# A change to a kernel

A Trainium2 kernel in raw Bass. Each change is traced through the code before it is run; then its result is given, and at the end why.

## The inputs

From the reference program:

~~~python
D_MODEL = 1024
BATCH = 1
SEQ = 1024
DEPTH = 1
DEC_BATCH = 8
DEC_SEQ = 1
PAST_LEN = 2048
PAGE_SIZE = 128
NSA_HEADS = 8
NSA_KV_HEADS = 2
NSA_GROUP = NSA_HEADS // NSA_KV_HEADS
HEAD_DIM = 64
ROPE_DIM = HEAD_DIM // 4
ROPE_THETA = 500000.0
CMP_BLOCK = 32
CMP_STRIDE = 16
SEL_BLOCK = 64
SEL_TOPN = 16
WINDOW = 512
Q_BLOCK = 128
FORCE_BONUS = 1000.0
N_NSA_ROWS = 4
DN_HEADS = 4
DN_HEAD_DIM = 128
DN_WIDTH = DN_HEADS * DN_HEAD_DIM
DN_CONV = 4
DN_CHUNK = 64
N_GROUPS = 4
EXPERTS_PER_GROUP = 8
N_EXPERTS = N_GROUPS * EXPERTS_PER_GROUP
TOP_K = 2
D_EXPERT = 512
MOE_BLOCK = 128
EPS = 1e-6
NSA_Q_COLS = NSA_HEADS * HEAD_DIM
NSA_KV_COLS = NSA_KV_HEADS * HEAD_DIM
SPLIT_SIZES = (NSA_Q_COLS,) + (NSA_KV_COLS,) * 6 + (NSA_HEADS * 3, 3 * DN_WIDTH, DN_HEADS, DN_HEADS, DN_WIDTH, D_MODEL, D_MODEL)
IN_COLS = sum(SPLIT_SIZES)
kernel_name = 'hybrid_nsa_gdn_hmoe_step'
~~~

The reference program's inputs, by name, type and shape:

~~~text
x_prompt: float32 [1, 1024, 1024]
x_sample: float32 [8, 1, 1024]
cache_nsa: float32 [1, 160, 128, 4, 2, 64]
page_table: int32 [8, 16]
state_win: float32 [1, 8, 512, 2, 2, 64]
state_dn_conv: float32 [1, 8, 3, 1536]
state_dn_S: float32 [1, 8, 4, 128, 128]
norm_mix: float32 [1, 1024]
w_in: float32 [1, 1024, 5408]
q_norm: float32 [1, 64]
k_norm: float32 [1, 3, 64]
cmp_pos: float32 [1, 2, 32, 64]
w_cmp: float32 [1, 2, 32, 64, 64]
dn_conv_w: float32 [1, 4, 1536]
dn_A_log: float32 [1, 4]
dn_dt_bias: float32 [1, 4]
dn_norm: float32 [1, 128]
w_proj_a: float32 [1, 512, 1024]
w_proj_b: float32 [1, 512, 1024]
w_out: float32 [1, 1024, 1024]
norm_ffn: float32 [1, 1024]
w_router_g: float32 [1, 1024, 4]
b_router_g: float32 [1, 4]
w_router_e: float32 [1, 1024, 32]
b_router_e: float32 [1, 32]
w_gate: float32 [1, 32, 1024, 512]
w_up: float32 [1, 32, 1024, 512]
w_down: float32 [1, 32, 512, 1024]
~~~

## The kernel

This version passes the check below. Parts that the changes do not touch are left out, as marked.

~~~python
from contextlib import ExitStack
import numpy as np
import concourse.bass as bass
from concourse import mybir
BF16 = mybir.dt.bfloat16
F32 = mybir.dt.float32
I32 = mybir.dt.int32
ALU = mybir.AluOpType
ACT = mybir.ActivationFunctionType
AX = mybir.AxisListType
P = 128
D = 1024
KD = D // P
# ... lines 14 to 16 left out
NT = TP // P
# ... lines 18 to 21 left out
NH, NKV, HD = 8, 2, 64
ROT = 8
DH, DD = 4, 128
DW = DH * DD
NE, NG, EPG = 32, 4, 8
# ... lines 27 to 35 left out
FIXED = 3
# ... lines 37 to 58 left out
RAB, RZ, RW = 1304, 1312, 1824
def constants():
    cols, where, at = [], {}, 0
# ... lines 62 to 115 left out
    def at(self, name, offset, shape, dt=F32):
        self.n += 1
        return self.nc.alloc_sbuf_tensor_at(f"{name}_{self.n}", shape, dt, offset=offset)
# ... lines 119 to 132 left out
        self.L, self.start, self.end = L, start, end
# ... lines 134 to 143 left out
A_R = A_OB + DH * TT * 4
A_RS = A_R + NT * RW * 4
A_DN = A_RS + RW * 4
A_OA = A_DN + 12 * TT * 4
# ... lines 148 to 153 left out
A_PIECE = A_R + 128
# ... lines 155 to 157 left out
def keep_awake(nc, C, bank, n):
    for i in range(n):
        nc.tensor.matmul(bank[:, 0:256], C["ident"], C["wide"], start=True, stop=True)
# ... lines 161 to 167 left out
def block_project(nc, L, PS, C, constants_in, table, x_p, x_s, norm_gain, w_in, hT, R, Rs, dnT, state_conv, conv_w, A_log, dt_bias, q_norm, k_norm, state_win, ab_p, ab_s,
# ... lines 169 to 172 left out
    with ctx:
        sem = L.signals.named("p_")
# ... lines 175 to 184 left out
        N = Region(L, A_DN, A_OA)
# ... lines 186 to 190 left out
        F = Region(L, A_FREE, A_END - 512)
# ... lines 192 to 196 left out
        gain = F("q_gain", [P, 3, HD])
# ... lines 198 to 207 left out
        for c, (pieces, at) in enumerate(loads):
# ... lines 209 to 242 left out
        def _(sp):
# ... lines 244 to 269 left out
            sp.dma_start(gain[:, 2, :], k_norm[1].unsqueeze(0).to_broadcast([P, HD])).then_inc(gain_loaded, 16)
# ... lines 271 to 284 left out
        def _(pe):
# ... lines 286 to 288 left out
                    ins = nc.tensor.transpose(PS[4][:, c * NR:(c + 1) * NR], rows[0:NR, c * P:(c + 1) * P], C["ident"][0:NR, 0:NR])
# ... lines 290 to 296 left out
                    ins = nc.tensor.transpose(PS[7][0:3 + TS, x * P:(x + 1) * P], dnT[:, 4 * j + x, TP - 3:TT], C["ident"])
# ... lines 298 to 302 left out
                    ins = nc.tensor.matmul(PS[4][0:n, 8 * t + c:8 * t + c + 1], acc[:, c % 2, t * P:t * P + n], C["ones"][:, 0:1], start=True, stop=True)
# ... lines 304 to 315 left out
                        ins = nc.tensor.transpose(out[:, t * P:(t + 1) * P], rn[:, k:k + 1].to_broadcast([P, P]), C["ident"])
                else:
                    ins = nc.tensor.transpose(out[:, 0:TS], rn[0:TS, 64 + c:65 + c].to_broadcast([TS, P]), C["ident"][0:TS, 0:TS])
                ins.then_inc(bcast_done, 1)
            def turn(t):
                pe.wait_ge(xn_ready, t + 1)
                if t >= 2:
                    pe.wait_ge(ht_done, t - 1)
                n = sizes[t]
                for k in range(KD):
                    ins = nc.tensor.transpose(PS[4 + 2 * (t % 2) + k // 4][:, (k % 4) * P:(k % 4) * P + n],
                                              xn[0:n, t % 2, k * P:(k + 1) * P], C["ident"][0:n, 0:n])
                ins.then_inc(turned, 1)
# ... lines 329 to 423 left out
        def _(pool):
            pool.wait_ge(head_loaded, 16)
            for t, n in enumerate(sizes):
                pool.wait_ge(squares_done, t + 1)
                pool.tensor_scalar(rms[0:n, t:t + 1], rms[0:n, t:t + 1], 1.0 / D, EPS, ALU.mult, ALU.add).then_inc(msq_done, 1)
# ... lines 429 to 456 left out
        def _(dve):
# ... lines 458 to 555 left out
            nc.vector.tensor_scalar(gain[:, 0, :], gain[:, 0, :], HD ** -0.5, None, ALU.mult).then_inc(gain_ready, 1)
# ... lines 557 to 574 left out
def block_delta(nc, L, PS, C, dnT, ab, S_out, s_stored):
    ctx = ExitStack()
    with ctx:
        sem = L.signals.named("g_")
        gsum_done, gcol_ready, rows_tp, grow_done, kk_done, qk_done = map(sem, ("gsum", "gcol", "rows_tp", "grow", "kk", "qk"))
# ... lines 580 to 592 left out
        B, A, low = ([t(f"{n}{i}", C4) for i in range(2)] for n in ("B", "A", "A_low"))
# ... lines 594 to 626 left out
                    ins = nc.tensor.transpose(PS[7][:, hs[h]], gcol[c % 2][:, h:h + 1].to_broadcast([P, P]), C["ident"])
# ... lines 628 to 635 left out
                    nc.tensor.transpose(PS[0][:, hs[h]], dnT[:, 4 + h, tok(c)], C["ident"])
                for h in heads:
                    ins = nc.tensor.transpose(PS[1][:, hs[h]], dnT[:, 8 + h, tok(c)], C["ident"])
# ... lines 639 to 747 left out
        def _(pool):
            def mask(c, l):
                if NL * c + l >= 2:
                    pool.wait_ge(w_done[1], NL * c + l - 1)
                nc.gpsimd.tensor_tensor(B[l % 2][:, :, :], bc64(C[f"level{LV[l]}"]), A[c % 2][:, :, :], ALU.mult).then_inc(mask_done, 1)
            def start(c):
# ... lines 754 to 756 left out
                nc.gpsimd.tensor_tensor(Bf[:, :, :], bc64(C["level1"]), A[c % 2][:, :, :], ALU.mult).then_inc(first_mask, 1)
# ... lines 758 to 782 left out
        def _(dve):
# ... lines 784 to 799 left out
            def coefficients(c):
# ... lines 801 to 806 left out
                nc.vector.tensor_tensor(A[i][dn, :, :], D1[dn, :, 64:P], beta(dn), ALU.mult).then_inc(a_ready, 1)
# ... lines 808 to 923 left out
def block_gate_compress(nc, L, PS, C, state_S, ab_s, S_out, s_stored, dnT, R, Rs, dn_norm, obT, gates_p, gates_s, qT, kT, cmp_pos, w_cmp, cpos, kv_cmp):
    ctx = ExitStack()
    with ctx:
        sem = L.signals.named("h_")
        gain_loaded, silu_done, zg_done, sq_done, ss_done, mean_done, r_done, y_done, y_tp_done, ob_act, ob_dve, dve_step = map(
            sem, ("gain", "silu", "zg", "sq", "ss", "mean", "r", "y", "y_tp", "ob_act", "ob_dve", "dve_step"))
        qk_tp_done, q_copied, k_copied = map(sem, ("qk_tp", "q_copied", "k_copied"))
# ... lines 931 to 937 left out
        T = Region(L, A_FREE, A_OS + 2048)
        sq, gain = T("h_sq", [P, 2, DH, P]), T("h_gain", [P, P])
# ... lines 940 to 947 left out
        tiles = [(dnT[:, 8:12, c * P:(c + 1) * P], R[:, c, RZ:RW].rearrange("p (h n) -> p h n", h=DH)) for c in range(NT)]
# ... lines 949 to 954 left out
        def _(sp):
# ... lines 956 to 963 left out
            sp.dma_start(gain[:, :], dn_norm.unsqueeze(0).to_broadcast([P, P])).then_inc(gain_loaded, 16)
# ... lines 965 to 1001 left out
        def _(pool):
# ... lines 1003 to 1009 left out
            for c, (o, z) in enumerate(tiles):
                pool.wait_ge(silu_done, c + 1)
                nc.gpsimd.tensor_tensor(z, z, gain[:, :].unsqueeze(1).to_broadcast([P, DH, P]), ALU.mult).then_inc(zg_done, 1)
            pool.wait_ge(silu_done, NT + 1)
            nc.gpsimd.tensor_tensor(zs[:, :], zs[:, :], gain[:, :], ALU.mult).then_inc(zg_done, 1)
# ... lines 1015 to 1017 left out
        def _(dve):
# ... lines 1019 to 1030 left out
            nc.vector.tensor_tensor(twin[:, :], C["ident"][:, 0:64], C["ident"][:, 64:P], ALU.add).then_inc(twin_ready, 1)
# ... lines 1032 to 1086 left out
        def _(pe):
            for x in range(2 * DH):
                ins = nc.tensor.transpose(PS[6][:, x * TS:(x + 1) * TS], ab_s[0:TS, 0, x:x + 1].to_broadcast([TS, P]), C["ident"][0:TS, 0:TS])
            ins.then_inc(row_done, 1)
            for c, n, x in cases:
# ... lines 1092 to 1094 left out
                    ins = nc.tensor.transpose(PS[2 * (c % 2)][:, j * P:j * P + n], x[:, j * P:(j + 1) * P], C["ident"][0:n, 0:n])
# ... lines 1096 to 1099 left out
                    ins = nc.tensor.transpose(PS[2 * (c % 2) + 1][:, j * P:j * P + n], x[:, at:at + P], C["ident"][0:n, 0:n])
                ins.then_inc(qk_tp_done, 1)
                if c == 1:
                    pe.wait_ge(pos_loaded, 16)
                    nc.tensor.transpose(PS[7][0:64, 0:64], pos[:, :], C["ident"][0:64, 0:64]).then_inc(pos_tp, 1)
# ... lines 1105 to 1111 left out
                    ins = nc.tensor.matmul(out, bv[:, h, b:b + 1].to_broadcast([P, P]), C["ident"], start=False, stop=True)
# ... lines 1113 to 1141 left out
            def turn(c):
                pe.wait_ge(y_done, c + 1)
                if c >= 4:
                    pe.wait_ge((ob_act, ob_dve)[c % 2], (c - 4) // 2 + 1)
                for h in range(DH):
                    ins = nc.tensor.transpose(turned[c % 4][:, h * P:(h + 1) * P], tiles[c][1][:, h, :], C["ident"])
                ins.then_inc(y_tp_done, 1)
# ... lines 1149 to 1162 left out
            nc.tensor.transpose(PS[3][:, 0:P], zs[:, :], C["ident"]).then_inc(y_tp_done, 1)
# ... lines 1164 to 1169 left out
def block_cmp_norm(nc, L, PS, C, k_gain, n, B, kc, kcT, base, end, bank=0, values=None):
    ctx = ExitStack()
    with ctx:
        sem = L.signals.named(f"r{B}_")
        loaded, mean_done, r_done, k_ready, tp_done, copied, dve_step = map(sem, ("loaded", "mean", "r", "k_ready", "tp", "copied", "dve_step"))
        T = Region(L, base, end)
        gain = T("r_gain", [P, HD])
# ... lines 1177 to 1182 left out
        def _(sp):
            sp.dma_start(gain[:, :], k_gain.unsqueeze(0).to_broadcast([P, HD])).then_inc(loaded, 16)
# ... lines 1185 to 1195 left out
        def _(dve):
# ... lines 1197 to 1213 left out
            for s in range(B):
                dve.wait_ge(tp_done, s + 1)
                nc.vector.tensor_copy(kcT[:, s, 0:n], PS[bank + s % 2][:, 0:n]).then_inc(copied, 1)
        @block.tensor
        def _(pe):
            pe.wait_ge(k_ready, 1)
            for s in range(B):
                if s >= 2:
                    pe.wait_ge(copied, s - 1)
                nc.tensor.transpose(PS[bank + s % 2][:, 0:n], kc[:, s, :], C["ident"][0:n, 0:n]).then_inc(tp_done, 1)
def block_attend_prompt(nc, L, PS, C, qT, kT, kcT, kv_cmp, R, gates, oaT):
# ... lines 1225 to 1227 left out
    with ctx:
        sem = L.signals.named("a_")
        masks_ready, spread_ready, s_done, max_done, exp_done, sc_ready, tp_done, act_pt, dve_pt, pv_done, fin_done, o_done, dve_step, pool_step = map(
            sem, ("masks", "spread", "s", "max", "exp", "sc", "tp", "act_pt", "dve_pt", "pv", "fin", "o", "dve_step", "pool_step"))
        T = Region(L, A_MID - 2 * TT * 4, A_OA)
# ... lines 1233 to 1261 left out
        def at(i, branch, k):
            return (CMP, SEL + k * P, WINB + (k - window(i)) * P)[branch]
# ... lines 1264 to 1287 left out
        def _(pe):
            def score(u, k):
# ... lines 1290 to 1292 left out
                for piece in seg[k]:
# ... lines 1294 to 1296 left out
                    for part in piece:
                        branch, a, k0, tiles, col = part
# ... lines 1299 to 1317 left out
            def turn(f):
                u, k, n, quad = stream[f]
                i, j = units[u]
                if f >= 2:
                    pe.wait_ge(act_pt if on_act[f - 2] else dve_pt, copied[f - 2])
                bank = PS[4 + f % 2]
                if quad is None:
                    pe.wait_ge(spread_ready, u + 1)
                    for b in range(3):
                        ins = nc.tensor.transpose(bank[:, b * P:(b + 1) * P], spread[:, b * P:(b + 1) * P], C["ident"])
                else:
                    pe.wait_ge(exp_done, piece_base[u] + len(pieces(i)[0]) if k == 0 else piece_base[u + 1])
                    for x, (branch, g, at, keys, kt) in enumerate(quad):
                        ins = nc.tensor.transpose(bank[0:keys, x * P:(x + 1) * P], Pb[u % 2][:, g, at:at + keys], C["ident"])
                ins.then_inc(tp_done, 1)
# ... lines 1333 to 1361 left out
        def copy_quad(engine, f):
            u, k, n, quad = stream[f]
            engine.wait_ge(tp_done, f + 1)
# ... lines 1365 to 1380 left out
        def _(dve):
            step = Steps(dve, dve_step)
            def maxima(u, k):
# ... lines 1384 to 1387 left out
                for piece in seg[k]:
                    dve.wait_ge(s_done, n + 1)
                    for part in piece:
                        branch, a, k0, tiles, col = part
# ... lines 1392 to 1436 left out
        def _(pool):
            def widen(u):
                pool.wait_ge(sc_ready, u + 1)
                if u:
                    pool.wait_ge(tp_done, last_of_unit[u - 1] + 1)
# ... lines 1442 to 1454 left out
        def _(act):
            def exps(u, k):
# ... lines 1457 to 1459 left out
                if u >= 2:
                    act.wait_ge(tp_done, last_of_unit[u - 2] + 1)
                    act.wait_ge(sc_ready, u - 1)
                seen = 0
                for piece in seg[k]:
# ... lines 1465 to 1468 left out
                    for part in piece:
                        branch, a, k0, tiles, col = part
# ... lines 1471 to 1491 left out
class Values:
    def __init__(self, nc, L, cache, pages):
        self.cache, self.pages = cache, pages
        self.loaded = [nc.alloc_semaphore(f"value_loaded{i}") for i in range(2)]
# ... lines 1496 to 1507 left out
def block_window_keys(nc, L, PS, C, state_win, page_table, qT, kT, gates_s, qbd, snew, g64, pages, sw, cache, stage, key_loaded):
    ctx = ExitStack()
    with ctx:
        sem = L.signals.named("w_")
        zeroed, qbd_ready, loaded, pages_loaded, other_loaded, tp_done, act_copied, dve_copied, own_done, s_done, new_done = map(
# ... lines 1513 to 1536 left out
        def _(pe):
# ... lines 1538 to 1542 left out
            for b in range(TS):
# ... lines 1544 to 1546 left out
                    ins = nc.tensor.transpose(PS[b % 4][:, t * P:(t + 1) * P], kw[:, b, t, :], C["ident"])
                ins.then_inc(tp_done, 1)
# ... lines 1549 to 1553 left out
        def _(act):
            for b in range(0, TS, 2):
                act.wait_ge(tp_done, b + 1)
                nc.scalar.copy(kwT[:, b, :], PS[b % 4]).then_inc(act_copied, 1)
        @block.vector
        def _(dve):
            for b in range(1, TS, 2):
                dve.wait_ge(tp_done, b + 1)
# ... lines 1562 to 1567 left out
def block_cache_keys(nc, L, PS, C, cache, pages, w_cmp, cpos, qbd, kcs, vcs, stage, key_loaded, values):
    ctx = ExitStack()
    with ctx:
        sem = L.signals.named("k_")
        twin_ready, w_loaded, tp_done, act_copied, dve_copied, half_done, x_act, x_dve, s_done, kv_done, c_copied = map(
# ... lines 1573 to 1577 left out
        Y = Region(L, A_DN + 36864, A_OA - 2080)
# ... lines 1579 to 1583 left out
        def copies(engine, parity, done):
            def copy(b, n):
                half, q = n // 6, n % 6
                engine.wait_ge(tp_done, QS * b + n + 1)
# ... lines 1588 to 1626 left out
        def _(sp):
            for s in range(2, len(steps)):
                if s >= 3:
                    sp.wait_ge(tp_done, 6 * (s - 2))
                load_keys(sp, cache, pages, stage, key_loaded, s)
            sp.wait_ge(tp_done, 6 * 14)
# ... lines 1633 to 1636 left out
        def _(pool):
            values.load(pool, values.pool_loaded, 0, 16)
            values.load(pool, values.pool_loaded, 64, 66)
            pool.wait_ge(tp_done, 6 * 14)
# ... lines 1641 to 1644 left out
        def _(pe):
            def turn(b, n):
                half, q = n // 6, n % 6
                s = 2 * b + half
                if q == 0:
                    pe.wait_ge(key_loaded[s % 3], 16 * HP * (s // 3 + 1))
                m = QS * b + n
                if m >= 2:
                    pe.wait_ge((act_copied, dve_copied)[m % 2], (m - 2) // 2 + 1)
                for k in range(4):
                    ins = nc.tensor.transpose(PS[4 + n % 2][:, k * P:(k + 1) * P], stage[s % 3][:, 4 * (q % 2) + k, q // 2, :], C["ident"])
                ins.then_inc(tp_done, 1)
# ... lines 1657 to 1697 left out
        def _(dve):
            nc.vector.tensor_tensor(twin[:, :], C["ident"][:, 0:64], C["ident"][:, 64:P], ALU.add).then_inc(twin_ready, 1)
# ... lines 1700 to 1704 left out
        at = (MA0, MB0)[n // 4] + 512 * h + P * (n % 4)
# ... lines 1706 to 1708 left out
        at = 512 * h + P * (n % 4)
# ... lines 1710 to 1716 left out
def block_attend_sample(nc, L, PS, C, values, state_win, kcsT, vcs, qbd, snew, g64, sw, Rs, oaT, w_in, wg, g_loaded, w_a, w_b, wp, p_loaded):
    ctx = ExitStack()
    with ctx:
        sem = L.signals.named("b_")
# ... lines 1721 to 1753 left out
        def _(pe):
# ... lines 1755 to 1760 left out
            nc.tensor.transpose(PS[7][0:NCS, 0:64], pcg[:, 0:NCS], C["ident"][0:64, 0:64]).then_inc(ct_done, 1)
# ... lines 1762 to 1767 left out
                    ins = nc.tensor.transpose(PS[4 + h][:, t * 64:(t + 1) * 64], ss[:, k * P:(k + 1) * P], C["ident"][0:64, 0:64])
                ins.then_inc(pt_done, 1)
            for t in range(NW):
                ins = nc.tensor.transpose(PS[0][:, t * 64:(t + 1) * 64], sw[:, t * P:(t + 1) * P], C["ident"][0:64, 0:64])
# ... lines 1772 to 1798 left out
                ins = nc.tensor.transpose(PS[3][:, 8 * b:8 * b + 8], osb[:, b, :], C["ident"][0:NH, 0:NH])
# ... lines 1800 to 1816 left out
        def _(dve):
# ... lines 1818 to 1843 left out
            nc.vector.tensor_scalar(pdd[:, 0, :], C["ident"][0:64, 0:64], ss[:, PAST:PAST + 1], None, ALU.mult).then_inc(pd_ready, 1)
            nc.vector.tensor_scalar(pdd[:, 1, :], C["ident"][0:64, 0:64], sw[:, WIN:WIN + 1], None, ALU.mult).then_inc(pd_ready, 1)
# ... lines 1846 to 1861 left out
def block_merge(nc, L, PS, w_in, w_a, w_b, w_out, hT, oaT, obT, mixed, wg, sg, wp, g_loaded, p_loaded, wo, wo_loaded):
    ctx = ExitStack()
    with ctx:
        sem = L.signals.named("x_")
        mm_done, snapped, sum_done, sig_done, m_done, sg_ready, sp_ready, th_ready, to_ready, pool_step = map(
            sem, ("mm", "snapped", "sum", "sig", "m", "sg_ready", "sp_ready", "th_ready", "to_ready", "pool_step"))
        T = Region(L, A_RS, A_PIECE + 16384 * 7)
# ... lines 1869 to 1872 left out
        to = T("x_to", [P, 3, 2, HALF])
# ... lines 1874 to 1883 left out
        def _(sp):
# ... lines 1885 to 1892 left out
            sp.dma_start(wo[1][:, :, :], w_out[512:D].rearrange("(k p) n -> p k n", p=P)).then_inc(wo_loaded, 16)
# ... lines 1894 to 2011 left out
def block_out(nc, L, PS, C, weights, x_p, x_s, norm_ffn, w_rg, w_re, b_rg, b_re, mixed, wo, wo_loaded, h2_rows, logits, chosen, spare, y_p, y_s):
    ctx = ExitStack()
    with ctx:
        sem = L.signals.named("o_")
        small_loaded, scaled, zeroed, zero_stored, mm_done, x1_done, sq_done, mean_done, r_done, xn_done, h2_done, tp_done, x1T_done, lg_done, lg_copied, summed, part_done, step_sem, exp_in, exp_done = map(
            sem, ("small", "scaled", "zeroed", "zero_stored", "mm", "x1", "sq", "mean", "r", "xn", "h2", "tp", "x1T", "lg", "lg_copied", "summed", "part", "step", "exp_in", "exp"))
        x_loaded = [sem("x_loaded0"), sem("x_loaded1")]
        part_copied = [sem("part_copied0"), sem("part_copied1")]
        h2_stored = [sem("h2_stored0"), sem("h2_stored1")]
        x1_stored = [sem(f"x1_stored{i}") for i in range(3)]
# ... lines 2022 to 2033 stand in the diff
        wr = Z("o_wr", [P, KD, NG + NE])
        gk = Z("o_gk", [P, KD])
        bias = Z("o_bias", [P, NG + NE])
# ... lines 2037 to 2043 stand in the diff
        open_groups, group_scratch = V2("o_open_groups", [P, ROUTED, NG]), V2("o_group_scratch", [P, ROUTED, NG])
        le, others, scratch = (V2("o_" + n, [P, ROUTED, NE]) for n in ("le", "others", "scratch"))
        SAMPLE = 4
        block = ctx.enter_context(nc.Block())
        def store(sp, s):
            t, n = tiles[s]
            sp.wait_ge(h2_done, s + 1)
            sp.dma_start(h2_rows[t * P:t * P + n, :], h2p[0:n, s % 2, :]).then_inc(h2_stored[s % 2], 16)
        @block.sync
        def _(sp):
            for s, (t, n) in enumerate(tiles):
                if s >= 2:
                    sp.wait_ge(x1_done, s - 1)
                src = x_p[0, t * P:(t + 1) * P, :] if t < NT else x_s[:, 0, :]
                sp.dma_start(x[0:n, s % 2, :], src).then_inc(x_loaded[s % 2], 16)
                if s == 0:
                    sp.wait_ge(zeroed, 1)
                    sp.dma_start(h2_rows[TT:TT + 1, :].rearrange("p (h n) -> p h n", h=2), zrow).then_inc(zero_stored, 16)
                    sp.dma_start(gain[:, :], norm_ffn.unsqueeze(0).to_broadcast([P, D])).then_inc(small_loaded, 16)
# ... lines 2063 to 2065 left out
                    sp.dma_start(bias[:, 0:NG], b_rg.unsqueeze(0).to_broadcast([P, NG])).then_inc(small_loaded, 16)
                    sp.dma_start(bias[:, NG:NG + NE], b_re.unsqueeze(0).to_broadcast([P, NE])).then_inc(small_loaded, 16)
                if s >= 1:
                    store(sp, s - 1)
# ... lines 2070 to 2091 stand in the diff
            def project_pieces(s):
                pe.wait_ge(x1_done, s - 1)
                for half in range(2):
                    for i in range(2):
# ... lines 2096 to 2099 left out
            def fold_pieces(s):
                for half in range(2):
                    pe.wait_ge(part_copied[half], 1)
                    ins = nc.tensor.matmul(PS[2 * (s % 2) + half][0:TS, :], C["fold"], parts[:, half, :], start=True, stop=True)
                ins.then_inc(mm_done, 1)
            def router(s):
                n = tiles[s][1]
                pe.wait_ge(x1T_done, s + 1)
                if s == 0:
                    pe.wait_ge(scaled, 1)
                if s >= 2:
                    pe.wait_ge(lg_copied, s - 1)
                for k in range(KD):
                    ins = nc.tensor.matmul(PS[6 + s % 2][0:n, 0:NG + NE], x1T[:, s % 2, k, 0:n], wr[:, k, :], start=(k == 0), stop=(k == KD - 1))
                ins.then_inc(lg_done, 1)
            pe.wait_ge(wo_loaded, 32)
            project(0)
# ... lines 2117 to 2136 stand in the diff
            V = nc.vector
            ids = C["eid"].unsqueeze(1)
            def first_max(x, w, n, onehot, scratch, m):
                b3 = lambda x: x[:, 0:w, :].to_broadcast([P, w, n])
# ... lines 2141 to 2145 left out
            def route(s, w):
                t = tiles[s][0]
                ts, g, e = slice(t, t + w), logits[:, t:t + w, 0:NG], logits[:, t:t + w, NG:NG + NE]
                dve.wait_ge(lg_copied, s + w)
                first_max(g, w, NG, open_groups[:, 0:w, :], group_scratch[:, 0:w, :], gmax)
                V.tensor_tensor(ga[:, ts, :], g, gmax[:, 0:w, :].to_broadcast([P, w, NG]), ALU.subtract).then_inc(exp_in, 1)
                step(V.tensor_scalar(open_groups[:, 0:w, :], open_groups[:, 0:w, :], -1.0, BIG, ALU.add, ALU.mult))
                for i in range(w):
                    ins = V.tensor_tensor(le[:, i, :].rearrange("p (g e) -> p g e", g=NG), e[:, i, :].rearrange("p (g e) -> p g e", g=NG),
                                          open_groups[:, i, :].unsqueeze(2).to_broadcast([P, NG, EPG]), ALU.add)
                step(ins)
                first_max(le[:, 0:w, :], w, NE, oh[0][:, ts, :], scratch[:, 0:w, :], m1)
                step(V.scalar_tensor_tensor(others[:, 0:w, :], oh[0][:, ts, :], -3.0 * BIG, le[:, 0:w, :], ALU.mult, ALU.add))
                first_max(others[:, 0:w, :], w, NE, oh[1][:, ts, :], scratch[:, 0:w, :], m2)
                V.tensor_tensor(ex[:, ts, :], m2[:, 0:w, :], m1[:, 0:w, :], ALU.subtract).then_inc(exp_in, 1)
                step(V.tensor_tensor(A[:, ts, :], oh[0][:, ts, :], oh[1][:, ts, :], ALU.add))
                if t == NT:
                    step(V.tensor_tensor(A[:, NT, :], A[:, NT, :], C["tokvalid"].to_broadcast([P, NE]), ALU.mult))
                for i in range(s, s + w):
                    after = tiles[i + 1][0] if i < NT else NT + 1
                    step(V.tensor_tensor(tally[:, after, :], tally[:, tiles[i][0], :], A[:, tiles[i][0], :], ALU.add))
            step(V.memset(tally[:, 0, :], 0.0))
# ... lines 2168 to 2170 left out
            def copy_logits(s):
                t, n = tiles[s]
                dve.wait_ge(lg_done, s + 1)
                nc.vector.scalar_tensor_tensor(logits[0:n, t, :], PS[6 + s % 2][0:n, 0:NG + NE], r[0:n, t:t + 1], bias[0:n, :], ALU.mult, ALU.add).then_inc(lg_copied, 1)
            dve.wait_ge(small_loaded, 96)
            nc.vector.tensor_tensor(wr[:, :, :], wr[:, :, :], gk[:, :].unsqueeze(2).to_broadcast([P, KD, NG + NE]), ALU.mult).then_inc(scaled, 1)
            for s, (t, n) in enumerate(tiles):
                dve.wait_ge(mm_done, s + 1)
                dve.wait_ge(x_loaded[s % 2], 16 * (s // 2 + 1))
                if s >= 3:
                    dve.wait_ge(sq_done, s - 2)
                    dve.wait_ge(tp_done, s - 2)
                    dve.wait_ge(x1_stored[s % 3], 16 * (s // 3))
                for half in range(2):
                    cols = slice(512 * half, 512 * half + 512)
                    ins = nc.vector.tensor_tensor(x1[0:n, s % 3, cols], PS[2 * (s % 2) + half][0:n, :], x[0:n, s % 2, cols], ALU.add)
                ins.then_inc(x1_done, 1)
                if s + 1 == SAMPLE:
# ... lines 2189 to 2204 stand in the diff
                act.wait_ge(x1_done, s + 1)
                if s >= 1:
                    act.wait_ge(sq_done, s)
                nc.scalar.activation(junk[0:n, :], x1[0:n, s % 3, :], ACT.Square, accum_out=ss[0:n, t:t + 1]).then_inc(sq_done, 1)
                act.dma_start(y_p[t * P:(t + 1) * P, :] if t < NT else y_s, x1[0:n, s % 3, :]).then_inc(x1_stored[s % 3], 16)
                if s + 1 == SAMPLE:
                    act.wait_ge(part_done, 1)
                    act.wait_ge(zero_stored, 16)
                    nc.scalar.copy(parts[:, 0, :], PS[2 * (SAMPLE % 2)][:, :]).then_inc(part_copied[0], 1)
                act.wait_ge(tp_done, s + 1)
                if s >= 2:
                    act.wait_ge(lg_done, s - 1)
                for half in range(2):
                    ins = nc.scalar.copy(x1T[:, s % 2, 4 * half:4 * half + 4, 0:n], PS[4 + half][:, :].rearrange("p (k n) -> p k n", k=4)[:, :, 0:n])
# ... lines 2219 to 2225 stand in the diff
                act.wait_ge(stored, 16 * 3)
        @block.gpsimd
        def _(pool):
            pool.wait_ge(small_loaded, 96)
            for s, (t, n) in enumerate(tiles):
                pool.wait_ge(sq_done, s + 1)
# ... lines 2232 to 2242 stand in the diff
    piece = lambda name, i, k: L.at(f"f_{name}", A_PIECE + 16384 * i, [P, k, 4096 // k])
    wg, wu = ([piece(name, i, KD) for i in at] for name, at in (("wg", (4, 6, 0)), ("wu", (1, 2, 7))))
    wd = [piece("wd", i, 4) for i in (5, 3, 8)]
# ... lines 2246 to 2252 left out
    def load_up(queue, i, e, halves=(0, 1)):
        load_rows(queue, wu, w_up, i, e, u_loaded, halves)
    def load_down(queue, i, e, halves=(0, 1)):
        for h in halves:
            queue.dma_start(wd[i][:, 2 * h:2 * h + 2, :], of(w_down.rearrange("e (k p) n -> e p k n", p=P), e)[:, :, 2 * h:2 * h + 2, :].rearrange("a p k n -> (a p) k n")).then_inc(d_loaded[i][h], 16)
    return wg, wu, wd, g_loaded, u_loaded, d_loaded, load_gate, load_up, load_down
def block_experts(nc, L, PS, C, chosen, chosen_at, spare, weight, weights, h2_rows, tokens, slot_weight, blocks, start, y_p, y_s):
    ctx = ExitStack()
    with ctx:
        sem = L.signals.named("f_")
        wg, wu, wd, g_loaded, u_loaded, d_loaded, load_gate, load_up, load_down = weights
        xt_done, xT_act, xT_dve, gate_half, gate_done, up_half, up_done, silu_done, prod_done, a_done, at_done, aT_done, down_done, out_act, out_dve, gidx_ready, sidx_ready, scattered, held, order = map(
            sem, ("xt", "xT_act", "xT_dve", "gate_half", "gate", "up_half", "up", "silu", "prod", "a", "at", "aT", "down", "out_act", "out_dve", "gidx", "sidx", "scattered", "held", "order"))
        x_loaded, stored = ([sem(n + str(i)) for i in range(2)] for n in ("x_loaded", "stored"))
        NT1 = NT + 1
# ... lines 2268 to 2275 stand in the diff
        sg, a = T("f_sg", [P, 3, P]), T("f_a", [P, 3, P])
        aT = T("f_aT", [P, 3, P])
        val_at = T.start
        out = [T(f"f_out{i}", [P, D]) for i in range(2)]
# ... lines 2280 to 2283 left out
        N = lambda region, name, n: region("t_" + name, [P, NT1, n])
        Z = Region(L, A_OB + 4096, A_R)
        hot_at = Z.start
        hot, eq = Z("t_hot", [P, 2 * NT1, SLOTS]), Z("t_eq", [P, 2 * NT1, MAXBLK])
        fixed_is = L.at("t_fixed_is", hot_at, [P, FIXED, NT1, SLOTS])
        val = L.at("t_val", val_at, [P, 2 * NT1, 2, MAXBLK])
        tmp2 = L.at("t_tmp2", scratch_at, [P, NT1, NE])
        oh, A, tally, ga, ex = (chosen["first"], chosen["second"]), chosen["A"], chosen["tally"], chosen["ga"], chosen["ex"]
        jump, tmp = L.at("t_jump", chosen_at, [P, NE, len(RANK_AT)]), L.at("t_tmp", chosen_at + 4 * NE * (NT1 + 1), [P, NT1, NE])
# ... lines 2293 to 2295 left out
        O_ = Region(L, A_PIECE + 9 * 16384, chosen_at)
        far, w1, den = O_("t_far", [P, MAXBLK]), N(O_, "w1", 1), N(O_, "den", 1)
        shift, second, over, end, end2, excl = (T("t_" + n, [P, NE]) for n in ("shift", "second", "over", "end", "end2", "excl"))
        offset, fixed_at, fixed_w1, fixed_w2 = (N(T, n, FIXED) for n in ("offset", "fixed_at", "fixed_w1", "fixed_w2"))
        fixed_val, ebs = T("t_fixed_val", [P, NT1, FIXED, 2]), T("t_ebs", [P, MAXOVER])
        slotf, pos, base = N(Z, "slotf", 2), N(Z, "pos", 2), N(Z, "base", 2)
        iota = Z("t_iota", [P, SLOTS])
        b3 = lambda x, n: x.to_broadcast([P, NT1, n])
        rank = PS[7][:, 0:NT1 * NE].rearrange("p (t e) -> p t e", e=NE)
# ... lines 2305 to 2311 left out
        tiles = lambda b: 2 if short(b) else 3
        block = ctx.enter_context(nc.Block())
        def further(engine, each):
            engine.wait_ge(counted, 2)
# ... lines 2316 to 2355 left out
        def _(pool):
# ... lines 2357 to 2368 left out
            for b in range(2):
                pool.wait_ge(listed, b + 1)
                gather(b)
            for b in range(NSTEP):
                pool.wait_ge(xt_done, b + 1)
                if b + 2 < FIXED:
                    pool.wait_ge(listed, b + 3)
                elif b + 2 == FIXED:
                    pool.wait_ge(all_listed, 2)
# ... lines 2378 to 2396 left out
        def _(pe):
# ... lines 2398 to 2403 left out
                    ins = nc.tensor.transpose(PS[k // 4][:, (k % 4) * SLOTS:(k % 4) * SLOTS + slots_of(b)], x[b % 2][slots(b), k * P:(k + 1) * P], C["ident"][slots(b), slots(b)])
# ... lines 2405 to 2435 left out
            def transposes(b):
                pe.wait_ge(a_done, b + 1)
                for j in range(tiles(b)):
                    ins = nc.tensor.transpose(PS[4][:, j * P:(j + 1) * P], a[:, j, :], C["ident"])
                ins.then_inc(at_done, 1)
            def down(b):
# ... lines 2442 to 2456 left out
                for k in range(4):
# ... lines 2458 to 2461 left out
                    for t in range(2):
                        nc.tensor.matmul(PS[5][row[3], 256 * t:256 * t + 256], part(t, k), wd[w][:, k, 768:D], start=(k == 0 and t == 0), stop=(k == 3 and t == 1))
                for k in range(4):
                    for t in range(3):
                        nc.tensor.matmul(PS[6][row[t], 0:256], part(t, k), wd[w][:, k, 512:768], start=(k == 0), stop=(k == 3))
                    ins = nc.tensor.matmul(PS[6][row[3], 0:256], part(2, k), wd[w][:, k, 768:D], start=(k == 0), stop=(k == 3))
                ins.then_inc(down_done, 1)
# ... lines 2469 to 2474 stand in the diff
            for f in range(FIXED):
                pe.wait_ge(fixed_hot, f + 1)
                for t in range(NT1):
                    n = count_rows(t)
                    ins = nc.tensor.matmul(fixed_bank[f], fixed_is[0:n, f, t, :], fixed_val[0:n, t, f, :], start=(t == 0), stop=(t == NT))
                ins.then_inc(fixed_done, 1)
            def table():
                for i in range(2 * NT1):
                    n = count_rows(i // 2)
                    if i % (2 * NT1 // PARTS) == 0:
                        pe.wait_ge(hot_ready, i // (2 * NT1 // PARTS) + 1)
                    ins = nc.tensor.matmul(PS[7][0:SLOTS, 320:320 + 2 * MAXBLK], hot[0:n, i, :], val[0:n, i, :, :].rearrange("p c b -> p (c b)"), start=(i == 0), stop=(i == 2 * NT1 - 1))
                ins.then_inc(table_done, 1)
            keep_awake(nc, C, PS[6], 14)
# ... lines 2489 to 2509 left out
        def _(act):
# ... lines 2511 to 2513 left out
            def silu(b):
# ... lines 2515 to 2517 left out
                nc.scalar.activation(sg[:, 0:tiles(b), :], PS[2][:, 0:P * tiles(b)].rearrange("p (j n) -> p j n", n=P), ACT.Silu).then_inc(silu_done, 1)
            def copy_out(b, par, count):
# ... lines 2520 to 2527 left out
                nc.scalar.copy(out[par][row[1], 768:D], PS[5][row[3], 256:512]).then_inc(out_act, 1)
            act.wait_ge(iota_done, 1)
            nc.scalar.copy(iota[:, :], PS[2][:, 0:SLOTS]).then_inc(iota_ready, 1)
            act.wait_ge(fixed_weights, FIXED)
            for j in range(3):
                ins = nc.scalar.copy(slot_weight[SLOTS:P, 0:FIXED, j], slot_weight[32 * j:32 * j + 32, 0:FIXED, j])
            ins.then_inc(fixed_spread, 1)
# ... lines 2535 to 2558 left out
        def _(dve):
# ... lines 2560 to 2564 left out
            def weighted(b, weight):
                dve.wait_ge(silu_done, b + 1)
                dve.wait_ge(up_done, b + 1)
                n = tiles(b)
# ... lines 2569 to 2571 left out
            def copy_out(b, par, count):
# ... lines 2573 to 2575 left out
                if short(b):
                    nc.vector.tensor_copy(out[par][slots(b), 512:D], PS[6][SHORT:P, :]).then_inc(out_dve, 1)
                    return
                nc.vector.tensor_copy(out[par][slots(b), 512:768], PS[6][slots(b), 0:256])
                nc.vector.tensor_copy(out[par][row[2], 768:D], PS[6][row[3], 0:256]).then_inc(out_dve, 1)
            def copies(b):
                dve.wait_ge(at_done, b + 1)
                nc.vector.tensor_copy(aT[:, 0:tiles(b), :], PS[4][:, 0:P * tiles(b)].rearrange("p (j n) -> p j n", n=P)).then_inc(aT_done, 1)
# ... lines 2584 to 2587 left out
            step(V.tensor_tensor(weight[:, :, 1], weight[:, :, 0], ex[:, :, 0], ALU.mult))
            step(V.tensor_scalar(offset[:, :, :], A[:, :, 0:FIXED], -4096.0, 4096.0, ALU.mult, ALU.add))
            V.tensor_copy(fixed_val[:, :, :, 0], C["tok"].rearrange("p (t k) -> p t k", k=2)[:, :, 0:1].to_broadcast([P, NT1, FIXED]))
# ... lines 2591 to 2598 stand in the diff
            V.memset(tokens[:, MAXBLK:MAXBLK + 2, 0], TT)
            V.memset(tokens[:, MAXBLK:MAXBLK + 2, 1], TS)
# ... lines 2601 to 2606 stand in the diff
                dve.wait_ge(fixed_done, f + 1)
                V.tensor_scalar(tokens[slot, f:f + 1, 0], fixed_bank[f][:, 0:1], float(TT), None, ALU.add).then_inc(listed, 1)
                step(V.tensor_scalar(far[slot, f:f + 1], fixed_bank[f][:, 0:1], float(-TS), 4096.0, ALU.is_lt, ALU.mult))
                step(V.scalar_tensor_tensor(tokens[slot, f:f + 1, 1], fixed_bank[f][:, 0:1], float(TS), far[slot, f:f + 1], ALU.add, ALU.add))
                V.tensor_copy(slot_weight[slot, f, :], fixed_bank[f][:, 1:2].to_broadcast([SLOTS, 3])).then_inc(fixed_weights, 1)
            fixed_list(0)
            def places():
# ... lines 2614 to 2624 left out
                V.tensor_copy(start[:, 0:FIXED], C["eid"][:, 0:FIXED])
# ... lines 2626 to 2630 left out
            def rooms():
                step(V.tensor_scalar(room[:, :], brief[:, :], float(SHORT - SLOTS), float(SLOTS), ALU.mult, ALU.add))
                step(V.tensor_tensor(room[:, :], room[:, :], most[:, :], ALU.add))
                step(V.memset(room[:, 0:FIXED], float(SLOTS)))
# ... lines 2635 to 2669 left out
            def overflow(cur):
                step(V.tensor_tensor(eb[:, :, :], cur[:, :].unsqueeze(1).to_broadcast([P, MAXOVER, NE]), C["blkid"][:, 0:MAXOVER].unsqueeze(2).to_broadcast([P, MAXOVER, NE]), ALU.is_le))
                step(V.tensor_reduce(ebs[:, :], eb[:, :, :], AX.X, ALU.add))
                V.tensor_scalar(blocks[0:1, NE:NE + MAXOVER], ebs[0:1, :], float(NE - 1), None, ALU.min).then_inc(counted, 1)
                V.tensor_scalar(blocks[0:1, NE + MAXOVER:NE + MAXOVER + 1], cur[0:1, NE - 1:NE], float(NSTEP), None, ALU.add).then_inc(counted, 1)
            def list_others():
                dve.wait_ge(table_done, 1)
                at = PS[7][slot, 320:320 + 2 * MAXBLK]
                V.tensor_scalar(tokens[slot, FIXED:MAXBLK, 0], at[:, FIXED:MAXBLK], float(TT), None, ALU.add).then_inc(all_listed, 1)
                step(V.tensor_scalar(far[slot, FIXED:MAXBLK], at[:, FIXED:MAXBLK], float(-TS), 4096.0, ALU.is_lt, ALU.mult))
                V.scalar_tensor_tensor(tokens[slot, FIXED:MAXBLK, 1], at[:, FIXED:MAXBLK], float(TS), far[slot, FIXED:MAXBLK], ALU.add, ALU.add).then_inc(all_listed, 1)
                V.tensor_copy(slot_weight[slot, FIXED:MAXBLK, :], at[:, MAXBLK + FIXED:2 * MAXBLK].unsqueeze(2).to_broadcast([SLOTS, MAXBLK - FIXED, 3])).then_inc(weights_copied, 1)
# ... lines 2682 to 2689 left out
            dve.wait_ge(fixed_spread, 1)
# ... lines 2691 to 2715 left out
def build(nc, I, O):
    L = Layout(nc)
    whole = nc.alloc_psum_tensor("psum", [P, 4096], F32)
    PS = [whole[:, 512 * i:512 * i + 512] for i in range(8)] + [whole[:, :]]
    table = L.at("constants", A_CONST, [P, CONST.shape[1]])
    C = {name: table[:, a:a + n] for name, (a, n) in WHERE.items()}
    C["wide"] = table[:, 0:256]
    hT = L.at("hT", A_HT, [P, KD, TT])
    R = L.at("R", A_R, [P, NT, RW])
# ... lines 2725 to 2757 left out
    g_loaded, p_loaded = ([nc.alloc_semaphore(f"{n}_loaded{i}") for i in range(2)] for n in ("g", "p"))
# ... lines 2759 to 2797 left out
    ins = {n: nc.dram_tensor(n, a.shape, mybir.dt.from_np(a.dtype), kind="ExternalInput").ap() for n, a in arrays.items()}
# ... lines 2799 to 2802 left out
~~~

## The check

Each version is built for the chip and then run in the instruction-level simulator with its race detector on. The run must end, and the outputs must be finite and agree with the reference within bounds. A version can fail by a data race, a semaphore race, a deadlock, NaN or inf, wrong values, a read of memory that it has not written, or a refusal by the build. The simulator fills memory that was never written with NaN and refuses most reads of bytes that still belong to an earlier tile.

## Change 1, to the kernel above

~~~diff
--- before.py
+++ after.py
@@ -2022,12 +2022,11 @@
         Y = Region(L, A_HT, A_CONST)
         x = Y("o_x", [P, 2, D])
         junk = Y("o_junk", [P, D])
-        h2 = Y("o_h2", [P, 2, D])
+        h2p = Y("o_h2p", [P, 2, D])
         x1T = Y("o_x1T", [P, 2, KD, P])
         gain = Y("o_gain", [P, D])
         load_gate, load_up, load_down = weights[6:]
         x1 = L.at("o_x1", A_OB + 4096, [P, 3, D])
-        h2p = L.at("o_h2p", A_PIECE + 32768, [P, 2, D])
         Z = Region(L, A_RS, A_PIECE + 65536)
         parts = Z("o_parts", [P, 2, 512])
         zrow = parts[0:1, :, :]
@@ -2037,7 +2036,7 @@
         by_row = lambda x: x.rearrange("p (k j r) -> p k r j", k=KD // 2, r=2)
         ss, mean, r = Z("o_ss", [P, 16]), Z("o_mean", [P, 16]), Z("o_r", [P, 16])
         tiles = [(t, P) for t in range(4)] + [(NT, TS)] + [(t, P) for t in range(4, NT)]
-        ROUTED = 2
+        ROUTED = 1
         V2 = Region(L, spare, A_OB + 4096)
         oh, A, tally, ga, ex = (chosen["first"], chosen["second"]), chosen["A"], chosen["tally"], chosen["ga"], chosen["ex"]
         gmax, index, m1, m2 = (V2("o_" + n, [P, ROUTED, 1]) for n in ("gmax", "index", "m1", "m2"))
@@ -2070,22 +2069,32 @@
                 if s in (2, 3, 4, 5):
                     (load_gate, load_up, load_down, load_gate)[s - 2](sp, s // 5, s // 5)
             sp.wait_ge(mm_done, NT + 1)
+            load_up(sp, 1, 1)
             load_gate(sp, 2, 2)
             load_up(sp, 2, 2)
             load_down(sp, 2, 2)
+            sp.wait_ge(lg_copied, NT + 1)
+            sp.wait_ge(zero_stored, 16)
+            load_down(sp, 1, 1)
             sp.wait_ge(h2_stored[0], 16 * 5)
             sp.wait_ge(h2_stored[1], 16 * 4)
-            sp.wait_ge(zero_stored, 16)
-            load_up(sp, 1, 1)
-            sp.wait_ge(lg_copied, NT + 1)
-            load_down(sp, 1, 1)
         @block.tensor
         def _(pe):
+            def turn(s):
+                n = tiles[s][1]
+                pe.wait_ge(x1_done, s + 1)
+                if s >= 1:
+                    pe.wait_ge(x1T_done, s)
+                for k in range(KD):
+                    ins = nc.tensor.transpose(PS[4 + k // 4][:, (k % 4) * P:(k % 4) * P + n], x1[0:n, s % 3, k * P:(k + 1) * P], C["ident"][0:n, 0:n])
+                ins.then_inc(tp_done, 1)
             def project(s):
                 t = tiles[s][0]
                 if s >= 2:
                     pe.wait_ge(x1_done, s - 1)
                 for half in range(2):
+                    if half and s >= 1:
+                        turn(s - 1)
                     for k in range(KD):
                         ins = nc.tensor.matmul(PS[2 * (s % 2) + half][:, :], mixed[k][:, t * P:t * P + P], wo[k // 4][:, k % 4, 512 * half:512 * half + 512], start=(k == 0), stop=(k == KD - 1))
                 ins.then_inc(mm_done, 1)
@@ -2117,20 +2126,17 @@
             for s, (t, n) in enumerate(tiles):
                 if s + 1 == SAMPLE:
                     project_pieces(s + 1)
+                    turn(s)
+                    fold_pieces(s + 1)
                 elif s + 1 < len(tiles):
                     project(s + 1)
-                pe.wait_ge(x1_done, s + 1)
-                if s >= 1:
-                    pe.wait_ge(x1T_done, s)
-                for k in range(KD):
-                    ins = nc.tensor.transpose(PS[4 + k // 4][:, (k % 4) * P:(k % 4) * P + n], x1[0:n, s % 3, k * P:(k + 1) * P], C["ident"][0:n, 0:n])
-                ins.then_inc(tp_done, 1)
-                if s + 1 == SAMPLE:
-                    fold_pieces(s + 1)
-                if s >= 1:
-                    router(s - 1)
+                else:
+                    turn(s)
+                if s < NT:
+                    router(s)
+            keep_awake(nc, C, PS[0], 2)
             router(NT)
-            keep_awake(nc, C, PS[0], 12)
+            keep_awake(nc, C, PS[0], 14)
         @block.vector
         def _(dve):
             step = Steps(dve, step_sem)
@@ -2189,16 +2195,19 @@
                     dve.wait_ge(part_done, 2)
                     dve.wait_ge(zero_stored, 16)
                     nc.vector.tensor_copy(parts[:, 1, :], PS[2 * (SAMPLE % 2) + 1][:, :]).then_inc(part_copied[1], 1)
+                if s >= 1:
+                    copy_logits(s - 1)
                 dve.wait_ge(r_done, s + 1)
                 if s >= 2:
-                    dve.wait_ge(h2_done, s - 1)
-                nc.vector.tensor_scalar(h2[0:n, s % 2, :], x1[0:n, s % 3, :], r[0:n, t:t + 1], None, ALU.mult).then_inc(xn_done, 1)
-                if s >= 2:
-                    copy_logits(s - 2)
-                    route(s - 2, 1)
-            copy_logits(NT - 1)
+                    dve.wait_ge(h2_stored[s % 2], 16 * (s // 2))
+                for i in range(2):
+                    ins = nc.vector.scalar_tensor_tensor(h2p[0:n, s % 2, :].rearrange("p (k r j) -> p k r j", k=KD // 2, r=2)[:, :, i, :], by_row(x1[0:n, s % 3, :])[:, :, i, :],
+                                                         r[0:n, t:t + 1], by_row(gain[0:n, :])[:, :, i, :], ALU.mult, ALU.mult)
+                ins.then_inc(h2_done, 1)
+                if s >= 1:
+                    route(s - 1, 1)
             copy_logits(NT)
-            route(NT - 1, 2)
+            route(NT, 1)
         @block.scalar
         def _(act):
             for s, (t, n) in enumerate(tiles):
@@ -2219,7 +2228,7 @@
                 ins.then_inc(x1T_done, 1)
             act.wait_ge(h2_done, NT + 1)
             act.dma_start(h2_rows[TP - P:TP, :], h2p[:, NT % 2, :]).then_inc(h2_stored[NT % 2], 16)
-            act.wait_ge(exp_in, 2 * NT)
+            act.wait_ge(exp_in, 2 * NT + 2)
             nc.scalar.activation(ga[:, :, :], ga[:, :, :], ACT.Exp).then_inc(exp_done, 1)
             nc.scalar.activation(ex[:, :, :], ex[:, :, :], ACT.Exp).then_inc(exp_done, 1)
             for stored in x1_stored:
@@ -2232,11 +2241,6 @@
                 nc.gpsimd.tensor_scalar(mean[0:n, t:t + 1], ss[0:n, t:t + 1], 1.0 / D, EPS, ALU.mult, ALU.add).then_inc(mean_done, 1)
                 pool.wait_ge(mean_done, s + 1)
                 nc.gpsimd.tensor_tensor(r[0:n, t:t + 1], mean[0:n, t:t + 1], C["mhalf"][0:n, 0:1], ALU.pow).then_inc(r_done, 1)
-                pool.wait_ge(xn_done, s + 1)
-                if s >= 2:
-                    pool.wait_ge(h2_stored[s % 2], 16 * (s // 2))
-                nc.gpsimd.tensor_tensor(h2p[0:n, s % 2, :].rearrange("p (k r j) -> p k r j", k=KD // 2, r=2), by_row(h2[0:n, s % 2, :]), by_row(gain[0:n, :]),
-                                        ALU.mult).then_inc(h2_done, 1)
 def expert_weights(L, w_gate, w_up, w_down):
     sem = L.signals.named("f_")
     g_loaded, u_loaded, d_loaded = ([[sem(f"{n}{i}_{h}") for h in range(2)] for i in range(3)] for n in ("g_loaded", "u_loaded", "d_loaded"))
@@ -2268,8 +2272,8 @@
         PARTS = 3
         step_sem, rank_done, iota_done, iota_ready, hot_ready, table_done, weights_copied, weights_spread = map(
             sem, ("step", "rank", "iota", "iota_ready", "hot_ready", "table", "weights_copied", "weights_spread"))
-        fixed_hot, fixed_done, listed, fixed_weights, fixed_spread, all_listed, counted = map(
-            sem, ("fixed_hot", "fixed_done", "listed", "fixed_weights", "fixed_spread", "all_listed", "counted"))
+        fixed_rank, fixed_hot, fixed_done, listed, fixed_weights, fixed_spread, all_listed, counted = map(
+            sem, ("fixed_rank", "fixed_hot", "fixed_done", "listed", "fixed_weights", "fixed_spread", "all_listed", "counted"))
         T = Region(L, A_HT, A_CONST)
         x = [T(f"f_x{i}", [P, D]) for i in range(2)]
         xT = [T(f"f_xT{i}", [P, KD, SLOTS]) for i in range(2)]
@@ -2469,6 +2473,8 @@
             cols = lambda x: x.rearrange("p t e -> p (t e)")
             count_rows = lambda t: P if t < NT else TS
             nc.tensor.matmul(PS[2][:, 0:P], C["ones"], C["strictT"], start=True, stop=True).then_inc(iota_done, 1)
+            nc.tensor.matmul(PS[6][:, 256:256 + FIXED * NT1], C["strictT"], A[:, :, 0:FIXED], start=True, stop=False)
+            nc.tensor.matmul(PS[6][:, 256:256 + FIXED * NT1], C["ones"], tally[:, 0:NT1, 0:FIXED], start=False, stop=True).then_inc(fixed_rank, 1)
             nc.tensor.matmul(PS[7][:, 0:NE * NT1], C["strictT"], cols(A[:, :, :]), start=True, stop=False)
             nc.tensor.matmul(PS[7][:, 0:NE * NT1], C["ones"], cols(tally[:, 0:NT1, :]), start=False, stop=True)
             nc.tensor.matmul(PS[7][:, NE * NT1:NE * NT1 + NE], C["ones"], tally[:, NT1, :], start=True, stop=True).then_inc(rank_done, 1)
@@ -2591,8 +2597,8 @@
             step(V.tensor_tensor(fixed_w1[:, :, :], oh[0][:, :, 0:FIXED], b3(weight[:, :, 0:1], FIXED), ALU.mult))
             step(V.tensor_tensor(fixed_w2[:, :, :], oh[1][:, :, 0:FIXED], b3(weight[:, :, 1:2], FIXED), ALU.mult))
             step(V.tensor_tensor(fixed_val[:, :, :, 1], fixed_w1[:, :, :], fixed_w2[:, :, :], ALU.add))
-            dve.wait_ge(rank_done, 1)
-            step(V.tensor_tensor(fixed_at[:, :, :], rank[:, :, 0:FIXED], offset[:, :, :], ALU.add))
+            dve.wait_ge(fixed_rank, 1)
+            step(V.tensor_tensor(fixed_at[:, :, :], PS[6][:, 256:256 + FIXED * NT1].rearrange("p (t e) -> p t e", e=FIXED), offset[:, :, :], ALU.add))
             dve.wait_ge(iota_ready, 1)
             for f in range(FIXED):
                 V.tensor_tensor(fixed_is[:, f, :, :], iota[:, :].unsqueeze(1).to_broadcast([P, NT1, SLOTS]), fixed_at[:, :, f:f + 1].to_broadcast([P, NT1, SLOTS]), ALU.is_equal).then_inc(fixed_hot, 1)
@@ -2601,6 +2607,7 @@
             step(V.tensor_scalar(second[:, :], C["eid"], -1.0, float(NE), ALU.mult, ALU.add))
             step(V.tensor_scalar(second[:, 0:FIXED], C["eid"][:, 0:FIXED], -1e6, -1e6, ALU.mult, ALU.add))
             V.tensor_scalar(blk128[:, :], C["blkid"], float(SLOTS), None, ALU.mult)
+            dve.wait_ge(rank_done, 1)
             step(V.tensor_copy(count[:, :], PS[7][:, NE * NT1:NE * NT1 + NE]))
             slot = slice(0, SLOTS)
             def fixed_list(f):
~~~

### Trace

1. Diff, hunk by hunk.
 - `h2` is dropped. `h2p` moves from `A_PIECE + 32768` into `Y` (`A_HT` to `A_CONST`) at the same size.
 - `ROUTED` goes from 2 to 1, which shrinks the `V2` scratch.
 - On SP, `load_up(1,1)` moves right after the `mm_done` wait, and `load_down(1,1)` now precedes the `h2_stored` waits.
 - On PE, `turn(s)` runs inside `project(s+1)`, `router(s)` closes trip s, and `keep_awake` calls on PS[0] change.
 - On DVE, `copy_logits(s-1)` and `route(s-1,1)` come one trip earlier, and DVE writes `h2p`, incrementing `h2_done`.
 - The `exp_in` target becomes 2*NT+2. The Pool product is gone.
 - In the experts, a new semaphore `fixed_rank` and two matmuls into PS[6][:, 256:283] are added. `fixed_at` reads these, and the `rank_done` wait moves to before `count`.

2. Space. `h2` was [P,2,D] and `h2p` is [P,2,D], so `Y` keeps its total. What still lives in piece 2? `h2p` has left, and `wu[1]` is piece 2, bytes 32768 to 49152 after `A_PIECE`. With NT=8, A_RS = A_R + 8*1824*4 = A_R + 58368 = A_PIECE + 58240, so the `Z` buffers sit in piece 3. The early load needs no `zero_stored` wait. Any matmul operand there is covered by `sp.wait_ge(mm_done, NT + 1)`.

3. `load_down(1,1)` fills piece 3 over `parts`, `wr`, `bias`, `ss`, `mean` and `r`, among others. Last readers: `zrow` is closed by `zero_stored` 16. `wr` ends with router(8), which raises lg_done to 9 before copy_logits(8). That copy reads `r` and `bias` and raises lg_copied to 9. The new `h2p` products read `r` too, and they stand ahead of copy_logits(8) in DVE's strict FIFO. Pool's reads of `ss` and `mean` precede r_done 9. `parts` was consumed by the fold before mm_done 5. All come before `sp.wait_ge(lg_copied, NT + 1)`.

4. PE start. project(0) gives mm_done 1. Trip 0: project(1) half 0 fills PS[2]; turn(0) waits x1_done 1 (of PE, DVE trip 0 needs only mm_done 1), fills PS[4] and PS[5], tp_done 1; half 1 gives mm_done 2. router(0) waits x1T_done 1, which ACT gives after tp_done 1, then lg_done 1. Trip 1: project(2) waits x1_done 1; turn(1) waits x1_done 2 and x1T_done 1. DVE trip 1 makes x1_done 2 from mm_done 2 before it asks lg_done 1. No cycle.

5. Middle, around the sample tile. Trip 3: project_pieces(4) waits x1_done 3. turn(3) waits x1_done 4, which follows mm_done 4, and x1T_done 3. Does DVE trip 3 block the fold? It adds, copies PS[1] into `parts` after part_done 2, and only then asks lg_done 3, which router(2) issued in trip 2. ACT trip 3 copies PS[0] before waiting tp_done 4. The fold then gives mm_done 5, and router(3) needs x1T_done 4 and lg_copied 2. DVE trip 4 adds on mm_done 5 and asks lg_done 4 from router(3). Every wait looks backwards.

6. End. Trip 7: project(8) contains turn(7); router(7) runs. Trip 8: turn(8) waits x1_done 9, so PS[0] and PS[1] have been read before `keep_awake(nc, C, PS[0], 2)` writes PS[0]. router(8) waits x1T_done 9 and lg_copied 7, both reachable. copy_logits count: trips 1 to 8 give 0 to 7, plus copy_logits(8), nine in all.

7. `h2p` on DVE. Are its inputs ready on the same engine, given the Vector-engine page's warning that DRAIN does not make a read-after-write safe? `dve.wait_ge(r_done, s + 1)` follows Pool, which follows sq_done, which follows x1_done s+1; so `x1` has landed. `gain` is covered by `dve.wait_ge(small_loaded, 96)` ahead of the loop. copy_logits(s-1) reads `r` of tile s-1, waited in the preceding trip.

8. Shapes and reuse. Output `[:, :, i, :]` is [n,4,128]; `by_row(...)` gives [n,4,128] with step 2; gain matches. The scalar is [n,1], and the value (x1*r)*gain equals the old product. Two instructions write the r=0 and r=1 halves; the last increments `h2_done`, and FIFO covers the first. Slot reuse: s=2 waits h2_stored[0] 16, s=3 h2_stored[1] 16, s=8 h2_stored[0] 64 (stores 0, 2, 4, 6). At most one store per slot flies, so no mixed increments arise. store(0) is issued in SP trip 1, before DVE trip 2 needs it. Final values are 80 and 64, as SP awaits, with store 8 from ACT. `xn_done` loses both its increment and its wait.

9. Routing. Routes 0 to 7 in the loop and route(8,1): nine times two makes exp_in 18 = 2*8+2. Before it was eight calls, 16. route(s-1) waits lg_copied s. The tally chain: tile 4 (t=8) writes tally[4], tile 8 writes tally[9]. `w` is always 1, so ROUTED = 1 suffices.

10. Experts, PS[6]. `A[:, :, 0:FIXED]` is [P,9,3], 27 columns; output is PS[6][:, 256:283], inside one bank. First matmul start, second accumulates onto set bits, as the PSUM page describes. Layout t*3+e matches `rearrange("p (t e) -> p t e", e=FIXED)`. The moving operand is 3-D while the output slice is 2-D; other calls flatten with `cols`, which these sliced columns do not permit. A matmul's moving operand takes several free dims, so hardware allows it; whether the builder demands equal ranks is not printed.

11. Does PE write bank 6 while DVE reads it? After `fixed_rank`, PE writes PS[7], then waits `fixed_hot`. DVE raises that only after `step` on `fixed_at`, which has read PS[6]. `keep_awake(nc, C, PS[6], 14)` comes after the fixed loop, so it is behind fixed_hot too. Its start clears bits in the bank but not the data in columns 256:283, which it does not write. PS[7] matmuls use another bank.

12. Later `rank_done`. Between `fixed_at` and the new wait DVE writes `fixed_is` (at `hot_at`, region Z), `tokens`, `second` and `blk128`. Could one overwrite `A` or `tally` while PE still reads them? `jump` and `tmp` alias that area, but no printed write to them stands before the wait. `blk128` is placed in an omitted line. `count` reads PS[7] after `dve.wait_ge(rank_done, 1)`, and later users of `rank` come behind it.

13. Weighing. Counts, banks and slot reuse agree, and no wait cycle appears. The riskiest new access is DVE's read of PS[6] beside `keep_awake`, closed by `pe.wait_ge(fixed_hot, f + 1)`. Residual doubt is the rank mismatch of the new matmul and the unseen `blk128` placement. The forecast is a pass.

Verdict before the run: it passes the check (chance of passing: 83 in 100).

### Result

The version passed the check. It also gave the right result on a Trainium2 chip.

## Why change 1 passed

A near version read memory that it had not written, or went out of bounds:

~~~text
RuntimeError: Attempt to read data for sbuf tensor c_ga_204_18785 (id: 209) accessed memory that's potentially conflicting with
  - ab_p_6_54 (line 118, 
~~~

From that version to this one:

~~~diff
--- before.py
+++ after.py
@@ -2229,5 +2229,5 @@
             act.wait_ge(h2_done, NT + 1)
             act.dma_start(h2_rows[TP - P:TP, :], h2p[:, NT % 2, :]).then_inc(h2_stored[NT % 2], 16)
-            act.wait_ge(exp_in, 2 * NT)
+            act.wait_ge(exp_in, 2 * NT + 2)
             nc.scalar.activation(ga[:, :, :], ga[:, :, :], ACT.Exp).then_inc(exp_done, 1)
             nc.scalar.activation(ex[:, :, :], ex[:, :, :], ACT.Exp).then_inc(exp_done, 1)
~~~

The easiest place to break is the count behind `nc.scalar.activation(ga[:, :, :], ga[:, :, :], ACT.Exp)`, which reads all nine tiles of `ga`.

Each `route` call raises `exp_in` twice, whatever its width. The passing kernel made eight calls: tiles 0 to 6 singly, then `route(NT - 1, 2)` for the last two. That gives 16, so `2 * NT` was exact there. The change makes eight single calls in the loop plus `route(NT, 1)`: nine calls, 18 increments. `act.wait_ge(exp_in, 2 * NT + 2)` again waits for the last one.

The near version differs only in this wait. Its 16 is met by the second raise in `route(7, 1)`, while `route(8, 1)` has yet to write `ga[:, 7, :]`, since `tiles[8]` is `(7, P)`. The message names a read of `c_ga` over bytes conflicting with `ab_p`: likely the first Exp reaching that unwritten slice. It names no instruction.

The deciding rule comes from the code: the awaited value must reach the increment that covers the last producer of the data read. The checker's refusal to read an earlier tile's bytes made the shortfall visible. No chip run of the near version is shown; there Exp could take old bytes and the late `route` could then overwrite its result.

The trace in hindsight. The forecast was right. Step 9 decided it: it counted "nine times two makes exp_in 18 = 2*8+2" and "Before it was eight calls, 16", which is exactly what separates the near version from this one. Step 13 ranked the PS[6] read as riskiest instead; the near run exercises the `exp_in` count.

Recounted: copy_logits nine; `h2_stored` finals 80 and 64; 27 columns at 256 to 283; `A_RS` at `A_PIECE` + 58240.

Step 10 left the 3-D moving operand against a 2-D output open; the pass shows that the build accepts it. Step 12 rested partly on left-out lines for `blk128`; the pass reveals no fault there, without showing its address.

To carry over. When a change splits or merges calls that each raise a semaphore a fixed number of times, recount the calls and compare the total with every wait on that semaphore. Also check which slice the last call writes and whether the waiting instruction reads it.
